# A change to a kernel

A Trainium2 kernel in raw Bass. Each change is traced through the code before it is run; then its result is given, and at the end why.

## The inputs

From the reference program:

~~~python
D_MODEL = 1024
BATCH = 1
SEQ = 512
DEPTH = 2
DEC_BATCH = 8
DEC_SEQ = 8
PAST_LEN = 4096
PAGE_SIZE = 128
N_AB = (DEPTH + 1) // 2
N_C = DEPTH // 2
D_A = D_MODEL // 2
POOL_WINDOWS = (2, 4, 8, 16)
N_POOL_GROUPS = len(POOL_WINDOWS)
POOL_GROUP = D_A // N_POOL_GROUPS
POOL_BUF = max(POOL_WINDOWS) - 1
D_B = D_MODEL // 2
CONV_K = 31
CONV_BUF = CONV_K - 1
D_C = D_MODEL
H_C = 8
CHUNK = 128
D_FF = 2816
FFN_K = 3
FFN_BUF = FFN_K - 1
EPS = 1e-6
kernel_name = "pool_conv_sgu_hybrid_step"
_drawn_inputs = setup_inputs
def setup_inputs(seed: int = 0) -> dict:
    key = jax.random.key(seed)
    ks = jax.random.split(key, 32)
    f32 = jnp.float32
    def nrm(k, shape, scale):
        return jax.random.normal(k, shape, f32) * scale
    return {
        "x_prompt": nrm(ks[0], (BATCH, SEQ, D_MODEL), 1.0),
        "x_sample": nrm(ks[1], (DEC_BATCH, DEC_SEQ, D_MODEL), 1.0),
        "state_pool": nrm(ks[2], (N_AB, DEC_BATCH, POOL_BUF, D_A), 1.0),
        "state_conv": nrm(ks[3], (N_AB, DEC_BATCH, CONV_BUF, D_B), 0.5),
        "state_ffn": nrm(ks[4], (DEPTH, DEC_BATCH, FFN_BUF, 2 * D_FF), 1.0),
        "mix_norm": 1.0 + nrm(ks[5], (DEPTH, D_MODEL), 0.02),
        "w_in_ab": nrm(ks[6], (N_AB, D_MODEL, D_A + 2 * D_B), D_MODEL ** -0.5),
        "pool_w": nrm(ks[7], (N_AB, N_POOL_GROUPS, POOL_GROUP, POOL_GROUP), POOL_GROUP ** -0.5),
        "pool_scale": 0.5 + nrm(ks[8], (N_AB, D_A), 0.05),
        "conv_w": nrm(ks[9], (N_AB, CONV_K, D_B), CONV_K ** -0.5),
        "conv_b": nrm(ks[10], (N_AB, D_B), 0.02),
        "conv_norm_g": 1.0 + nrm(ks[11], (N_AB, D_B), 0.02),
        "conv_norm_b": nrm(ks[12], (N_AB, D_B), 0.02),
        "w_out_ab": nrm(ks[13], (N_AB, D_A + D_B, D_MODEL), (D_A + D_B) ** -0.5),
        "w_in_c": nrm(ks[14], (N_C, D_MODEL, 2 * D_C), D_MODEL ** -0.5),
        "sgu_norm_g": 1.0 + nrm(ks[15], (N_C, D_C), 0.02),
        "sgu_norm_b": nrm(ks[16], (N_C, D_C), 0.02),
        "sgu_w": nrm(ks[17], (N_C, H_C, CHUNK, CHUNK), 0.5 * CHUNK ** -0.5),
        "sgu_bias": 1.0 + nrm(ks[18], (N_C, H_C, CHUNK), 0.1),
        "w_out_c": nrm(ks[19], (N_C, D_C, D_MODEL), D_C ** -0.5),
        "ffn_norm": 1.0 + nrm(ks[20], (DEPTH, D_MODEL), 0.02),
        "w_up": nrm(ks[21], (DEPTH, D_MODEL, 2 * D_FF), D_MODEL ** -0.5),
        "ffn_conv_w": nrm(ks[22], (DEPTH, FFN_K, 2 * D_FF), FFN_K ** -0.5),
        "ffn_conv_b": nrm(ks[23], (DEPTH, 2 * D_FF), 0.02),
        "w_down": nrm(ks[24], (DEPTH, D_FF, D_MODEL), D_FF ** -0.5),
        "final_norm": 1.0 + nrm(ks[25], (D_MODEL,), 0.02),
    }
def setup_inputs(seed=0):
    import zlib
    import numpy as np
    out = dict(_drawn_inputs(seed))
    spreads = {}
    factors = {'conv_b': 3.019,
     'conv_norm_g': 5.11,
     'conv_norm_b': 6.106,
     'sgu_norm_g': 23.207,
     'sgu_norm_b': 23.243,
     'ffn_conv_b': 3.2,
     'final_norm': 22.058,
     'pool_scale': 4.872,
     'ffn_norm': 2.768,
     'sgu_bias': 3.212}
    for name, (base, spread) in spreads.items():
        noise = np.random.default_rng([zlib.crc32(name.encode()), seed]).standard_normal(out[name].shape)
        drawn = base * np.exp(spread * noise) if base else spread * noise
        out[name] = __import__('jax').numpy.asarray(drawn.astype(out[name].dtype))
    for name, factor in factors.items():
        out[name] = (out[name] * factor).astype(out[name].dtype)
    return out
~~~

## The kernel

This version passes the check below. Parts that the changes do not touch are left out, as marked.

~~~python
from contextlib import ExitStack
import concourse.bass as bass
from concourse import mybir
F32 = mybir.dt.float32
F32R = mybir.dt.float32r
ALU = mybir.AluOpType
ACT = mybir.ActivationFunctionType
P = 128
PSUM_BANK = 512
WINDOWS = (2, 4, 8, 16)
def hybrid_trunk(nc, x, params, w_in_ab, pool_w, w_out_ab, w_in_c, w_out_c, w_up, w_down, gate_w, gate_bias,
                 gate_w_samples, pool_state, conv_state, ffn_state, state_pool, state_conv, y_prompt, y_sample,
                 pool_prompt, pool_old, pool_new, conv_prompt, conv_old, conv_new, sgu_v_prompt, sgu_v_sample,
                 ffn_rows):
    _, PR, D = y_prompt.shape
    NS, DS, _ = y_sample.shape
    SM = NS * DS
    T = PR + SM
    HALF = T // 2
    KD = D // P
    DH = D // 2
    KH = DH // P
    KF = w_down.shape[3] // P
    GROUPS = ((0, 8), (8, 8), (16, KF - 16))
# ... lines 25 to 31 stand in the diff
    CH = PR // P
    EPS = 1e-6
    RT = CH + 1
    U_IN0 = 0
    N_IN0 = 3 * KH
    U_OUT0 = U_IN0 + N_IN0
# ... lines 38 to 42 left out
    U_FFN = (U_FFN0, U_FFN1)
    N_UNITS = U_FFN1 + N_FFN
    U_GROUP = [sum(2 * n + KD for _, n in GROUPS[:g]) for g in range(len(GROUPS))]
    POOL_ORDER = tuple(reversed(range(KH)))
    PAIR_UNIT = (0, 3, 6, 9)
# ... lines 48 to 54 stand in the diff
    def tiles_of(u):
        if U_OUT0 <= u < U_FFN0:
            return KH
        for f in U_FFN:
            for b, (_, n) in zip(U_GROUP, GROUPS):
# ... lines 60 to 67 left out
    for name, n in param_tiles(KD, KH, KF, TAPS, FK):
# ... lines 69 to 72 left out
    GL = CB + PR + NS * (CB + DS)
    XL = PB + PR + NS * (PB + DS)
# ... lines 75 to 78 left out
    with ExitStack() as ctx:
        def sb(name, shape, dt=F32):
            return ctx.enter_context(nc.sbuf_tensor(name, shape, dt))
        def sem(name):
            return ctx.enter_context(nc.semaphore(name))
        ctx.enter_context(nc.allow_non_contiguous_dma(reason="small state rows"))
        X = sb("residual", [P, KD, T])
        xh = sb("x_hi", [P, KD, T], F32R)
        xl = sb("x_lo", [P, KD, T], F32R)
# ... lines 88 to 97 left out
        sq = sb("squares", [P, 2, T])
        sqacc = sb("squares_sum", [P, T])
# ... lines 100 to 106 left out
        arena = sb("arena", [P, ARENA])
# ... lines 108 to 117 left out
        conv_o = cut(0, KH, T)
# ... lines 119 to 126 left out
        glu = cut(XA0 + KH * XL, KH, GL)
# ... lines 128 to 144 left out
        block_w = cut(G0 + 2 * KD * P + T, KD, SM)[0:SM]
        PS = ctx.enter_context(nc.psum_tensor("psum", [P, 8, PSUM_BANK], F32))
        acc = lambda slot: PS[:, 2 * slot:2 * slot + 2, 0:HALF]
        S0, S1, M0, M1 = 4, 5, 6, 7
        halves = lambda v: v.rearrange("p (a t) -> p a t", a=2)
        smp = lambda v, n=DS: v.rearrange("p (s t) -> p s t", t=n)
        ld_x = [sem(f"ld_x{k}") for k in range(KD)]
        ld_p0, ld_par, ld_pw = sem("ld_p0"), sem("ld_par"), sem("ld_pool_w")
        ld_ps, ld_cs, ld_fs = sem("ld_pool_state"), sem("ld_conv_state"), sem("ld_ffn_state")
        ld_gw, ld_gb = sem("ld_gate_w"), sem("ld_gate_b")
        raw_ready = [sem("raw_ready0"), sem("raw_ready1")]
        hi_ready, lo_ready, unit_done, acc_free = sem("w_hi_ready"), sem("w_lo_ready"), sem("unit_done"), sem("acc_free")
        const_ready, ident_ready, corr_ready = sem("const_ready"), sem("ident_ready"), sem("corr_ready")
        states_ready = sem("states_ready")
        xh_ready, xl_ready = sem("xh_ready"), sem("xl_ready")
        sq_ready, sq_added = sem("sq_ready"), sem("sq_added")
        var_mm, std_ready, rinv_ready, diag_ready = sem("var_mm"), sem("std_ready"), sem("rinv_ready"), sem("diag_ready")
        bc_mm, rstd_ready = sem("bc_mm"), sem("rstd_ready")
# ... lines 163 to 168 stand in the diff
        pool_mm, hh_ready, h_lo_ready = sem("pool_mm"), sem("hh_ready"), sem("h_lo_ready")
        ya_read, ya_hi, ya_ready = sem("ya_read"), sem("ya_hi"), sem("ya_ready")
        mean_mm, cent_ready = sem("mean_mm"), sem("cent_ready")
        csq_ready, csq_added = sem("csq_ready"), sem("csq_added")
        cn_ready, cs_ready = sem("cn_ready"), sem("cs_ready")
        st_out = sem("st_out")
        tap0_ready, tap1_ready, tap_ready = sem("tap0_ready"), sem("tap1_ready"), sem("tap_ready")
        silu_ready, h_ready, pad_ready, stash_ready = sem("silu_ready"), sem("h_ready"), sem("pad_ready"), sem("stash_ready")
        st_ffn, gw_ready = sem("st_ffn"), sem("gate_w_ready")
        vsum = sem("vsum")
        vsq_ready, vsq_added = sem("vsq_ready"), sem("vsq_added")
        vn_ready, va_ready, v_T = sem("vn_ready"), sem("va_ready"), sem("v_T")
        vrow_ready, st_v, z_mm, zb_ready = sem("vrow_ready"), [sem("st_v0"), sem("st_v1")], sem("z_mm"), sem("zb_ready")
        uz_ready = sem("uz_ready")
        y_row_done = sem("y_row_done")
        xg_ready, y_T, yrow_ready, y_scaled, st_y = sem("xg_ready"), sem("y_T"), sem("yrow_ready"), sem("y_scaled"), sem("st_y")
        st_state = sem("st_state")
# ... lines 186 to 191 left out
        def _(sp):
            def load(slot, u, src):
                if not isinstance(u, int) or u >= 2:
                    sp.wait_ge(lo_ready, u - 1)
                sp.dma_start(w_raw[slot][:, 0:src.shape[1]], src).then_inc(raw_ready[slot], 16)
# ... lines 197 to 204 left out
            for k in range(KD):
                sp.dma_start(X[:, k, :], x[:, k, :]).then_inc(ld_x[k], 16)
# ... lines 207 to 211 left out
            for u in range(2, N_IN0):
                load(u % 2, U_IN0 + u, w_in_ab[u])
                if u == 3:
                    sp.dma_start(poolw[:, :, :], pool_w).then_inc(ld_pw, 16)
                    sp.dma_start(pool_old[:, :, :], state_pool[0, :, DS:PB, :]).then_inc(st_state, 16)
                    sp.dma_start(conv_old[:, :, :], state_conv[0, :, DS:CB, :]).then_inc(st_state, 16)
# ... lines 218 to 220 left out
            for layer in range(2):
# ... lines 222 to 224 left out
                for (t0, n), ub in zip(GROUPS, U_GROUP):
# ... lines 226 to 228 left out
            for n, r in enumerate((0, 2, CH)):
# ... lines 230 to 232 left out
                else:
                    sp.dma_start(ys_rows, y_rows[P - SM:P, CH, :]).then_inc(st_y, 16)
            sp.wait_ge(st_state, 16 * 2)
            sp.wait_ge(st_out, 16 * 4)
            sp.wait_ge(st_ffn, 16 * 2)
            sp.wait_ge(st_v[0], 16 * KD)
            sp.wait_ge(st_v[1], 16 * KD)
# ... lines 240 to 247 stand in the diff
                                                start=(first and n == 0), stop=(final and n == 2))
                return last
            def weights(u):
                pe.wait_ge(lo_ready, u + 1)
                if not isinstance(u, int) or u >= 2:
                    pe.wait_ge(acc_free, u - 1)
            def unit(q, u, nk, rh, rl, ready=None, base=0, middle=None, r0=0, order=None):
                weights(u)
                order = order or range(nk)
                for at, k in enumerate(order):
                    if ready is not None:
                        pe.wait_ge(ready, base + at + 1)
                    last = products(q, k, r0 + k, nk, rh, rl, at == 0, at == nk - 1)
                    if middle is not None and at == nk // 2:
                        middle()
                last.then_inc(unit_done, 1)
            def two_units(u, nk, rh, rl, ready, base):
                for q in range(2):
                    weights(u + q)
                    for k in range(nk - 1):
                        if q == 0:
                            pe.wait_ge(ready, base + k + 1)
                        products((u + q) % 4, k, k, nk, rh, rl, k == 0, False)
                pe.wait_ge(ready, base + nk)
                for q in range(2):
                    products((u + q) % 4, nk - 1, nk - 1, nk, rh, rl, False, True).then_inc(unit_done, 1)
            def row_sums(src, first=True, final=True, bank=S0, at=0):
                for r in range(RT):
                    lo = r * P if r < CH else T - P
                    last = nc.tensor.matmul(PS[:, bank, at + r:at + r + 1], src[:, lo:lo + P], ones[:, 0:1],
                                            start=(first and r == 0), stop=(final and r == RT - 1),
                                            skip_group_check=True)
                return last
            def spread(r):
                pe.wait_ge(diag_ready, r + 1)
                nc.tensor.matmul(PS[:, M0, 0:PR], ones[:, :], diag[:, 0:CH, :], start=True, stop=True)
                nc.tensor.matmul(PS[:, M1, 0:SM], ones[:, :], diag[:, CH, P - SM:P], start=True, stop=True)\
                    .then_inc(bc_mm, 1)
            def norm_sums(n, r, bank=S0, at=0):
                pe.wait_ge(sq_added, (KD - 1) * (n + 1))
# ... lines 288 to 312 stand in the diff
                if c:
                    pe.wait_ge(conv_whole, c)
                else:
                    pe.wait_ge(acc_free, U_IN0 + 3)
                for n in range(PE_TAPS):
                    k = V_TAPS + n
                    pe.wait_ge(tap_w_ready, PE_TAPS * c + n + 1)
                    last = nc.tensor.matmul(PS[:, S0, 0:PR], tap_w[:, n, :], glu[:, c, k:k + PR],
                                            start=(n == 0), stop=(n == PE_TAPS - 1))
                last.then_inc(conv_mm, 1)
            def pool_map(n, slot, free):
                pe.wait_ge(d_ready, n + 1)
                pe.wait_ge(acc_free, free)
# ... lines 326 to 332 left out
                nc.tensor.matmul(PS[:, 2 * slot, 0:SM], w, d_t[n][:, PR:T], start=True, stop=True).then_inc(pool_mm, 1)
            def conv_mean(c):
                for half in range(2):
                    last = nc.tensor.matmul(PS[:, M0 + half, 0:HALF], ones[:, :],
# ... lines 337 to 339 left out
            def in_units(*us):
                for u in us:
                    unit(u % 4, U_IN0 + u, KD, xh, xl)
# ... lines 343 to 345 left out
            pool_map(0, 0, U_IN0 + 7)
# ... lines 347 to 349 left out
            pool_map(1, 1, U_IN0 + 10)
# ... lines 351 to 353 left out
            pool_map(2, 0, U_IN0 + 11)
            conv_taps(3)
            pool_map(3, 1, U_IN0 + 12)
            pe.wait_ge(ya_read, 6)
            def ya_unit(m, middle=None):
                unit(m % 4, U_OUT0 + m, KH, hh, hl, ya_ready if m == 0 else None, 0, middle, order=POOL_ORDER)
# ... lines 360 to 365 stand in the diff
            ya_unit(1)
            ya_unit(2)
            ya_unit(3)
            pe.wait_ge(csq_added, KH - 1)
# ... lines 370 to 378 left out
            def plain_units(u0, nk, rh, rl, n):
                with pe.Fori(0, n // 4) as i:
                    for q in range(4):
                        unit(q, i * 4 + (u0 + q), nk, rh, rl)
# ... lines 383 to 408 left out
            def out_rows(j, m):
# ... lines 410 to 414 left out
                nc.tensor.transpose(PS[:, M1, 0:P], xg[:, j, T - P:T], ident[:, :]).then_inc(y_T, 1)
# ... lines 416 to 424 left out
            def v_turn(m):
# ... lines 426 to 432 left out
                nc.tensor.transpose(PS[0:SM, M1, 0:P], V[:, m, PR:T], ident[:, :]).then_inc(v_T, 1)
            def gate(m):
# ... lines 435 to 445 left out
            def v_mean():
                pe.wait_ge(vsum, KD - 1)
                for half in range(2):
                    last = nc.tensor.matmul(PS[:, S0 + half, 0:HALF], ones[:, :],
                                            sq[:, 0, half * HALF:(half + 1) * HALF], start=True, stop=True)
                last.then_inc(mean_mm, 1)
            def v_var():
                pe.wait_ge(vsq_added, KD - 1)
                pe.wait_ge(cent_ready, KH + KD)
                row_sums(sqacc).then_inc(var_mm, 1)
# ... lines 456 to 479 left out
            pe.wait_ge(sq_added, (KD - 1) * 4 + KD - 2)
            row_sums(sqacc, final=False)
            pe.wait_ge(sq_ready, KD * 5)
            row_sums(sq[:, 1, :], first=False).then_inc(var_mm, 1)
            out_rows(1, KD - 1)
        @block.scalar
        def _(act):
            act.dma_start(par[:, 0:NP0], params[:, 0:NP0]).then_inc(ld_p0, 16)
            def split(slot, u, pair, nk):
                act.wait_ge(raw_ready[slot % 2], (pair + 1) * 16)
                if not isinstance(u, int) or u >= 4:
                    act.wait_ge(unit_done, u - 3)
                nc.scalar.activation(w_hi[slot][:, 0:nk * P], w_raw[slot % 2][:, 0:nk * P], ACT.Copy).then_inc(hi_ready, 1)
            def split_n(u):
                if u < N_UNITS:
                    split(u % 4, u, u // 2, tiles_of(u))
# ... lines 496 to 498 left out
            def gain_hi(n, m, gname, gi):
                act.wait_ge(*((ld_x[m], 16) if n == 0 else (acc_free, X_FINAL[n] + m + 1)))
                nc.scalar.activation(xh[:, m, :], X[:, m, :], ACT.Identity, bias=0.0,
                                     scale=pcol(gname, gi)).then_inc(xh_ready, 1)
            def square(n, m, r):
                if m == 0:
                    if r:
                        act.wait_ge(var_mm, r)
                        act.wait_ge(bc_mm, r)
                    if n == 1:
# ... lines 509 to 514 stand in the diff
                act.wait_ge(var_mm, r + 1)
                nc.scalar.activation(std[:, :], PS[:, bank, at:at + RT], ACT.Sqrt, bias=eps[:, 0:1],
                                     scale=1.0 / width).then_inc(std_ready, 1)
            def take_rstd(r, dst):
                act.wait_ge(bc_mm, r + 1)
                nc.scalar.activation(dst[:, 0:PR], PS[:, M0, 0:PR], ACT.Copy)
                nc.scalar.activation(dst[:, PR:T], PS[:, M1, 0:SM], ACT.Copy).then_inc(rstd_ready, 1)
            def table_for(n, func):
                nc.scalar.activation(table[:, n:n + 1], eps[:, 0:1], func)
            act.wait_ge(const_ready, 2)
            table_for(0, ACT.Sqrt)
            act.wait_ge(ld_p0, 16)
            for m in range(KD):
                gain_hi(0, m, "mix_norm", m)
# ... lines 529 to 548 stand in the diff
                else:
                    act.wait_ge(ld_par, 16)
                    act.wait_ge(ident_ready, 1)
                for n in range(PE_TAPS):
# ... lines 553 to 559 stand in the diff
                g = POOL_ORDER[n]
                act.wait_ge(acc_free, U_IN0 + POOL_UNIT[n] + 1)
                new = smp(xa[:, g, PB + PR:XL], PB + DS)[:, :, PB:]
                nc.scalar.activation(d_t[n][:, 0:PR], xa[:, g, PB:PB + PR], ACT.Copy, scale=-float(WINDOWS[g]))
                nc.scalar.activation(smp(d_t[n][:, PR:T]), new, ACT.Copy, scale=-float(WINDOWS[g])).then_inc(wx_ready, 1)
                nc.scalar.activation(smp(new_x[:, g, :]), new, ACT.Copy).then_inc(new_packed, 1)
            def pool_hi(n, slot):
                g = POOL_ORDER[n]
                act.wait_ge(pool_mm, n + 1)
                if n == 0:
                    act.wait_ge(pool_scale_ready, 1)
                nc.scalar.activation(d_t[n][:, PR:T], PS[:, 2 * slot, 0:SM], ACT.Identity, bias=0.0,
                                     scale=pcol("pool_scale", g)).then_inc(ya_read, 1)
                nc.scalar.activation(d_t[n][:, 0:PR], PS[:, M0, 0:PR], ACT.Identity, bias=0.0,
# ... lines 574 to 589 stand in the diff
                    diagonals(u // 3 - 1)
                if u == 8:
                    pool_hi(0, 0)
                if u == 11:
                    pool_hi(1, 1)
            diagonals(3)
            window_x(3)
            table_for(1, ACT.Sqrt)
            pool_hi(2, 0)
            split_n(U_OUT0 + 3)
            pool_hi(3, 1)
            for c in range(KH):
                last = nc.scalar.activation(smp(new_glu[:, c, :]), smp(glu[:, c, CB + PR:GL], CB + DS)[:, :, CB:],
                                            ACT.Copy)
            last.then_inc(new_packed, 1)
            def states_out():
                act.wait_ge(new_packed, KH + 1)
                act.wait_ge(acc_free, U_IN0 + N_IN0)
# ... lines 608 to 610 left out
                act.dma_start(conv_prompt, glu[:, :, PR:PR + CB]).then_inc(st_out, 16)
                act.dma_start(conv_new, new_glu).then_inc(st_out, 16)
            def conv_square(c):
# ... lines 614 to 616 left out
                nc.scalar.activation(d_t[c], conv_o[:, c, :], ACT.Square).then_inc(csq_ready, 1)
            def conv_silu(c):
# ... lines 619 to 622 left out
                nc.scalar.activation(hh[:, KH + c, :], conv_o[:, c, :], ACT.Copy).then_inc(hh_ready, 1)
# ... lines 624 to 643 left out
            def ffn(layer):
                n = 2 * layer + 1
                r = (2, 5)[layer]
                for g, ((t0, nt), ub) in enumerate(zip(GROUPS, U_GROUP)):
# ... lines 648 to 656 left out
                    def step(i, ahead, before=None, start=False):
                        for j in range(2):
                            ahead(j)
                            if start and j == 0:
                                root(r, D)
                                take_rstd(r, rstd)
                            if j == 0 and before is not None:
                                product_hi(before)
                            act.wait_ge(acc_free, i * 2 + (u0 + j + 1))
                            act.wait_ge(pad_ready, (i + c0) * 2 + (j + 1))
                            ti = i + (t0 + j * KF)
                            nc.scalar.activation(cv[:, j, :], up[:, j, 0:CL], ACT.Identity,
                                                 bias=pcol("ffn_conv_b", ti + layer * 2 * KF),
                                                 scale=pcol("ffn_conv_w", ti + layer * FK * 2 * KF)).then_inc(tap0_ready, 1)
                            if j == 0:
                                act.wait_ge(tap_ready, (i + c0) * 2 + 1)
                                nc.scalar.activation(cv[:, 0, :], cv[:, 0, :], ACT.Silu).then_inc(silu_ready, 1)
# ... lines 674 to 736 left out
            def v_take(m):
# ... lines 738 to 743 left out
                nc.scalar.activation(v_rows[m % 2][0:SM, CH, :], PS[0:SM, M1, 0:P], ACT.Copy).then_inc(vrow_ready, 1)
                act.wait_ge(vrow_ready, 2 * m + 2)
                act.dma_start(sgu_v_prompt[0, 0, :, m * P:(m + 1) * P], v_rows[m % 2][:, CH - 1, :]).then_inc(st_v[m % 2], 16)
                act.dma_start(sgu_v_sample[0, :, :, m * P:(m + 1) * P].rearrange("s t p -> (s t) p"),
                              v_rows[m % 2][0:SM, CH, :]).then_inc(st_v[m % 2], 16)
# ... lines 749 to 789 left out
        def _(pool):
# ... lines 791 to 800 left out
            def split(slot, u, nk):
                pool.wait_ge(hi_ready, u + 1)
                nc.gpsimd.tensor_tensor(w_lo[slot][:, 0:nk * P], w_raw[slot % 2][:, 0:nk * P],
                                        w_hi[slot][:, 0:nk * P].bitcast(F32), ALU.subtract).then_inc(lo_ready, 1)
# ... lines 805 to 820 stand in the diff
            def windows(n):
                g = POOL_ORDER[n]
                pool.wait_ge(acc_free, U_IN0 + POOL_UNIT[n] + 1)
                if n == 0:
# ... lines 825 to 829 left out
                src, lo, width = xa[:, g, :], 0, 1
                for level in range(g + 1):
                    dst = pool_tmp[level % 2]
                    lo += width
                    nc.gpsimd.tensor_tensor(dst[:, lo:XL], src[:, lo:XL], src[:, lo - width:XL - width], ALU.add)\
# ... lines 835 to 840 left out
                nc.gpsimd.tensor_tensor(src[:, PB:PB + w - 1], src[:, PB:PB + w - 1], corr[:, c0:c0 + w - 1], ALU.mult)\
# ... lines 842 to 845 left out
                nc.gpsimd.tensor_tensor(d_t[n][:, 0:PR], src[:, PB:PB + PR], d_t[n][:, 0:PR], ALU.add)
                nc.gpsimd.tensor_tensor(smp(d_t[n][:, PR:T]), smp(src[:, PB + PR:XL], PB + DS)[:, :, PB:],
                                        smp(d_t[n][:, PR:T]), ALU.add).then_inc(d_ready, 1)
            def pool_lo(n):
                g = POOL_ORDER[n]
# ... lines 851 to 857 stand in the diff
                if u == 9:
                    pool_lo(0)
            windows(3)
            pool_lo(1)
            pool_lo(2)
            split_n(U_OUT0 + 3)
            pool_lo(3)
            for m in range(1, 2 * KD):
                split_n(U_OUT0 + m + 3)
            pool.wait_ge(st_out, 16 * 4)
            pool.wait_ge(xl_ready, 2 * KD)
            nc.gpsimd.memset(up[:, :, 0:FB], 0.0).then_inc(pads_zero, 1)
            def ffn(layer):
                for g, ((t0, nt), ub) in enumerate(zip(GROUPS, U_GROUP)):
# ... lines 872 to 879 left out
                    def step(i, ahead, start=False):
                        for j in range(2):
                            if start and layer == 0 and j == 0:
                                pool.wait_ge(ld_fs, 16)
                            if not (layer == 0 and start):
                                pool.wait_ge(tap_ready, (i + c0) * 2 + (j - 1))
                            pads(j, i)
                            ahead(j)
                            pool.wait_ge(acc_free, i * 2 + (u0 + j + 1))
                            ti = i + (t0 + j * KF)
                            dst = stash[:, :, ti:ti + 1] if isinstance(ti, int) else stash[:, :, bass.ds(ti, 1)]
                            nc.gpsimd.tensor_copy(dst[:, 0:FB, :].rearrange("p r o -> p (r o)"), up[:, j, PR:PR + FB])\
                                .then_inc(stash_ready, 1)
                            nc.gpsimd.tensor_copy(
                                dst[:, FB:, :].rearrange("p (s r) o -> p s (r o)", r=FB),
                                smp(up[:, j, FB + PR:UL], FB + DS)[:, :, DS:DS + FB]).then_inc(stash_ready, 1)
                    first = 0
                    if g == 0:
                        for e in range(2):
                            step(e, lambda j: split_n(u0 + 2 * e + j + 3), start=(e == 0))
                        first = 1
# ... lines 901 to 910 left out
            for m in range(KD):
                split_n(U_IN1 + m + 3)
                if m == 2:
# ... lines 914 to 916 left out
                    nc.gpsimd.affine_select(out=block_w, in_=block_w, compare_op=ALU.is_ge, fill=0.0, base=0,
                                            pattern=[[0, KD], [1, SM]], channel_multiplier=-1).then_inc(gw_ready, 1)
                if m == 1:
                    pool.wait_ge(acc_free, U_IN1 + 2)
                    pool.wait_ge(bc_mm, 4)
                    nc.gpsimd.tensor_tensor(sq[:, 0, :], V[:, 0, :], V[:, 1, :], ALU.add).then_inc(vsum, 1)
                elif m > 1:
                    pool.wait_ge(acc_free, U_IN1 + m + 1)
                    pool.wait_ge(vsum, m - 1)
                    nc.gpsimd.tensor_tensor(sq[:, 0, :], sq[:, 0, :], V[:, m, :], ALU.add).then_inc(vsum, 1)
# ... lines 927 to 929 left out
            pool.wait_ge(xl_ready, 4 * KD)
# ... lines 931 to 935 left out
        def _(dve):
            def x_lo(n, m, gname, gi):
                dve.wait_ge(xh_ready, KD * n + m + 1)
                nc.vector.scalar_tensor_tensor(out=xl[:, m, :], in0=X[:, m, :], scalar=pcol(gname, gi),
                                               in1=xh[:, m, :].bitcast(F32), op0=ALU.mult, op1=ALU.subtract)\
                    .then_inc(xl_ready, 1)
            def add_square(n, m):
                dve.wait_ge(sq_ready, KD * n + m + 1)
                if m > 1:
                    dve.wait_ge(sq_added, (KD - 1) * n + m - 1)
                nc.vector.tensor_tensor(sqacc[:, :], sqacc[:, :], sq[:, m % 2, :], ALU.add).then_inc(sq_added, 1)
            def residual(u, m):
                dve.wait_ge(unit_done, u + 1)
                nc.vector.tensor_tensor(halves(X[:, m, :]), acc(u % 2), halves(X[:, m, :]), ALU.add)\
                    .then_inc(acc_free, 1)
            def factors(r):
# ... lines 952 to 954 left out
                if r < 6:
                    for t in range(RT):
                        last = nc.vector.tensor_scalar(diag[:, t, :], ident[:, :], rinv[:, t:t + 1], None, ALU.mult)
                    last.then_inc(diag_ready, 1)
            def scaled(u, dst):
                dve.wait_ge(unit_done, u + 1)
                nc.vector.tensor_tensor(halves(dst), acc(u % 2), halves(rstd[:, :]), ALU.mult).then_inc(acc_free, 1)
            def scaled_padded(slot, u, dst, pad):
                dve.wait_ge(unit_done, u + 1)
                nc.vector.tensor_tensor(dst[:, pad:pad + HALF], PS[:, 2 * slot, 0:HALF], rstd[:, 0:HALF], ALU.mult)
                nc.vector.tensor_tensor(dst[:, pad + HALF:pad + PR], PS[:, 2 * slot + 1, 0:PR - HALF],
                                        rstd[:, HALF:PR], ALU.mult)
                n = NS * (pad + DS)
# ... lines 968 to 983 stand in the diff
            def make_glu(c):
                if c == 0:
                    dve.wait_ge(pads_zero, 2)
                    dve.wait_ge(states_ready, 2)
                    dve.wait_ge(ld_par, 16)
                a_t, g_t = ag[:, 2 * (c % 2), :], ag[:, 2 * (c % 2) + 1, :]
                dve.wait_ge(sig_ready, c + 1)
                nc.vector.tensor_tensor(glu[:, c, CB:CB + PR], a_t[:, 0:PR], g_t[:, 0:PR], ALU.mult)\
                    .then_inc(glu_ready, 1)
# ... lines 993 to 1065 stand in the diff
            for c in range(KH):
                nc.vector.scalar_tensor_tensor(out=halves(conv_o[:, c, :]), in0=PS[:, M0:M1 + 1, 0:HALF],
                                               scalar=-1.0 / DH, in1=halves(conv_o[:, c, :]), op0=ALU.mult,
                                               op1=ALU.add).then_inc(cent_ready, 1)
            residual(U_OUT0 + 1, 1)
            for c in (0, 2):
                dve.wait_ge(csq_ready, c + 2)
                nc.vector.tensor_tensor(d_t[c], d_t[c], d_t[c + 1], ALU.add).then_inc(csq_added, 1)
            dve.wait_ge(csq_added, 2)
            nc.vector.tensor_tensor(d_t[0], d_t[0], d_t[2], ALU.add).then_inc(csq_added, 1)
# ... lines 1076 to 1080 left out
            def conv_norm(c):
                nc.vector.tensor_tensor(conv_o[:, c, :], conv_o[:, c, :], rstd[:, :], ALU.mult).then_inc(cn_ready, 1)
# ... lines 1083 to 1097 left out
            for m in range(KD):
                dve.wait_ge(acc_free, U_OUT0 + m + 1)
# ... lines 1100 to 1103 left out
            def ffn(layer):
                n = 2 * layer + 1
                r = (2, 5)[layer]
                for g, ((t0, nt), ub) in enumerate(zip(GROUPS, U_GROUP)):
                    u0 = U_FFN[layer] + ub
                    c0 = layer * KF + t0
                    def product_lo(i):
# ... lines 1111 to 1117 left out
                        nc.vector.tensor_tensor(smp(lo_[:, PR:T]), smp(cv[:, 2, PR:PR + NS * (FB + DS)], FB + DS)[:, :, FB:],
                                                smp(hi_[:, PR:T].bitcast(F32)), ALU.subtract).then_inc(h_lo_ready, 1)
                    def step(i, before=None):
                        for j in range(2):
                            u = i * 2 + (u0 + j)
                            if layer or g or not isinstance(i, int) or i > 0:
                                dve.wait_ge(stash_ready, (i + c0) * 4 + (2 * j - 2))
                            scaled_padded(j, u, up[:, j, :], FB)
                            if j == 0 and before is not None:
                                product_lo(before)
                            dve.wait_ge(tap0_ready, (i + c0) * 2 + (j + 1))
                            ti = i + (t0 + j * KF)
                            for k in range(1, FK):
                                if k > 1:
                                    dve.wait_ge(tap1_ready, (i + c0) * 2 + (j + 1))
                                nc.vector.scalar_tensor_tensor(
                                    out=cv[:, j, :], in0=up[:, j, k:k + CL],
                                    scalar=pcol("ffn_conv_w", ti + (layer * FK + k) * 2 * KF), in1=cv[:, j, :],
                                    op0=ALU.mult, op1=ALU.add).then_inc(tap1_ready if k == 1 else tap_ready, 1)
                        dve.wait_ge(silu_ready, i + c0 + 1)
                        dve.wait_ge(tap_ready, (i + c0) * 2 + 2)
                        nc.vector.tensor_tensor(cv[:, 2, :], cv[:, 0, :], cv[:, 1, :], ALU.mult).then_inc(h_ready, 1)
# ... lines 1140 to 1181 left out
            def v_center(m):
                nc.vector.scalar_tensor_tensor(out=halves(V[:, m, :]), in0=PS[:, S0:S1 + 1, 0:HALF],
                                               scalar=-1.0 / D, in1=halves(V[:, m, :]), op0=ALU.mult,
                                               op1=ALU.add).then_inc(cent_ready, 1)
            def add_v_square(m):
# ... lines 1187 to 1189 left out
                nc.vector.tensor_tensor(sqacc[:, :], sqacc[:, :], sq[:, m % 2, :], ALU.add).then_inc(vsq_added, 1)
# ... lines 1191 to 1226 left out
            for n, r in enumerate((0, 2, CH)):
                if r < CH:
                    rows = y_rows[:, r, :]
                    nc.vector.tensor_scalar(rows, rows, rinv[:, r:r + 1], None, ALU.mult).then_inc(y_row_done, 1)
                else:
                    rows = y_rows[P - SM:P, CH, :]
                    nc.vector.tensor_scalar(rows, rows, rinv[P - SM:P, CH:CH + 1], None, ALU.mult).then_inc(y_row_done, 1)
def param_tiles(KD, KH, KF, TAPS, FK):
    return [("mix_norm", 2 * KD), ("ffn_norm", 2 * KD), ("final_norm", KD), ("pool_scale", KH), ("conv_b", KH),
            ("conv_norm_g", KH), ("conv_norm_b", KH), ("sgu_norm_g", KD), ("sgu_norm_b", KD), ("conv_w", TAPS * KH),
            ("ffn_conv_w", 2 * FK * 2 * KF), ("ffn_conv_b", 2 * 2 * KF)]
def kernel(**inputs):
# ... lines 1239 to 1245 left out
    kh = dh // P
    kf = a["w_down"].shape[1] // P
    taps, fk = a["conv_w"].shape[1], a["ffn_conv_w"].shape[1]
    pb, cb, fb = (a["state_pool"].shape[2], taps - 1, fk - 1)
    def columns(w, order):
        k, n = w.shape
# ... lines 1252 to 1258 stand in the diff
    tokens = np.concatenate([a["x_prompt"].reshape(pr, d), a["x_sample"].reshape(ns * ds, d)])
    gw = a["sgu_w"][0]
    samples = np.zeros((ns, ds, kd, ns, ds), np.float32)
    for s in range(ns):
        samples[s, :, :, s, :] = gw[:, :ds, :ds].transpose(2, 0, 1)
    arrays = {
        "x": tokens.reshape(pr + ns * ds, kd, P).transpose(2, 1, 0),
        "params": np.concatenate([a[name].reshape(-1, P) for name, _ in param_tiles(kd, kh, kf, taps, fk)]).T,
# ... lines 1267 to 1275 left out
        "gate_w_samples": samples.reshape(ns * ds, kd, ns * ds),
# ... lines 1277 to 1306 left out
~~~

## The check

Each version is built for the chip and then run in the instruction-level simulator with its race detector on. The run must end, and the outputs must be finite and agree with the reference within bounds. A version can fail by a data race, a semaphore race, a deadlock, NaN or inf, wrong values, a read of memory that it has not written, or a refusal by the build. The simulator fills memory that was never written with NaN and refuses most reads of bytes that still belong to an earlier tile.

## Change 1, to the kernel above

~~~diff
--- before.py
+++ after.py
@@ -25,7 +25,7 @@
     PB = state_pool.shape[2]
     CB = state_conv.shape[2]
     TAPS = CB + 1
-    PE_TAPS = 8
+    PE_TAPS = 10
     V_TAPS = TAPS - PE_TAPS
     FB = ffn_state.shape[3] // NS
     FK = FB + 1
@@ -48,7 +48,7 @@
     POOL_UNIT = (2, 5, 8, 11)
     IN0 = [None] * N_IN0
     for c, u in enumerate(PAIR_UNIT):
-        IN0[u], IN0[u + 1] = KH + c, 2 * KH + c
+        IN0[u], IN0[u + 1] = 2 * KH + c, KH + c
     for g, u in zip(POOL_ORDER, POOL_UNIT):
         IN0[u] = g
     assert KH == 4 and not any(u % 4 for u in (U_OUT0, U_FFN0, U_IN1, U_OUT1, U_FFN1, *U_GROUP))
@@ -163,6 +163,7 @@
         sig_ready, glu_ready = sem("sig_ready"), sem("glu_ready")
         conv_step, pads_zero = sem("conv_step"), sem("pads_zero")
         tap_w_ready, conv_mm, conv_whole = sem("tap_w_ready"), sem("conv_mm"), sem("conv_whole")
+        conv_samples = sem("conv_samples")
         new_packed = sem("new_packed")
         wx_ready, win_step, d_ready = sem("window_x_ready"), sem("win_step"), sem("d_ready")
         pool_scale_ready = sem("pool_scale_ready")
@@ -240,8 +241,10 @@
             sp.wait_ge(st_y, 16 * RT)
         @block.tensor
         def _(pe):
-            def products(q, k, r_at, nk, rh, rl, first, final, slot=None):
+            def products(q, k, r_at, nk, rh, rl, first, final, slot=None, lo=None):
                 for n, (w, r) in enumerate(((w_hi, rh), (w_hi, rl), (w_lo, rh))):
+                    if n == 2 and lo is not None:
+                        pe.wait_ge(lo_ready, lo + 1)
                     for half in range(2):
                         last = nc.tensor.matmul(PS[:, 2 * (q % 2 if slot is None else slot) + half, 0:HALF], w[q][:, k * P:(k + 1) * P],
                                                 r[:, r_at, half * HALF:(half + 1) * HALF],
@@ -288,25 +291,28 @@
                 if n == 0:
                     pe.wait_ge(const_ready, 1)
                 row_sums(sqacc, bank=bank, at=at).then_inc(var_mm, 1)
-            def first_products(k):
-                for q in range(2):
-                    if k == 0:
-                        weights(q)
-                    pe.wait_ge(xl_ready, k + 1)
-                    last = products(q, k, k, KD, xh, xl, k == 0, k == KD - 1)
-                    if k == KD - 1:
-                        last.then_inc(unit_done, 1)
+            def first_products(q, k):
+                if k == 0:
+                    pe.wait_ge(hi_ready, q + 1)
+                pe.wait_ge(xl_ready, k + 1)
+                last = products(q, k, k, KD, xh, xl, k == 0, k == KD - 1, lo=q if k == 0 else None)
+                if k == KD - 1:
+                    last.then_inc(unit_done, 1)
             def third_unit():
                 pe.wait_ge(lo_ready, U_IN0 + 3)
                 for k in range(KD):
-                    if k == 2:
+                    if k == 1:
                         norm_sums(0, 0, M1, P)
-                    if k == KD - 2:
+                    if k == 4:
                         spread(0)
                     last = products(2, k, k, KD, xh, xl, k == 0, k == KD - 1, 2)
                 last.then_inc(unit_done, 1)
-            for k in range(KD):
-                first_products(k)
+            for q in range(2):
+                for k in range(2):
+                    first_products(q, k)
+            for k in range(2, KD):
+                for q in range(2):
+                    first_products(q, k)
             third_unit()
             def conv_taps(c):
                 pe.wait_ge(glu_ready, 2 * c + 2)
@@ -360,6 +366,7 @@
             ya_unit(0)
             pe.wait_ge(ya_read, 2 * KH)
             pe.wait_ge(conv_whole, KH)
+            pe.wait_ge(conv_samples, KH)
             for c in range(KH):
                 last = conv_mean(c)
             last.then_inc(mean_mm, 1)
@@ -509,6 +516,9 @@
                         act.wait_ge(st_out, 16 * 4)
                 elif m >= 3:
                     act.wait_ge(sq_added, (KD - 1) * n + m - 2)
+                if n == 0 and m == 0:
+                    nc.scalar.activation(PS[:, M0:M1 + 1, 0:HALF], halves(X[:, m, :]), ACT.Square).then_inc(sq_ready, 1)
+                    return
                 dst = sqacc[:, :] if m == 0 else sq[:, m % 2, :]
                 nc.scalar.activation(dst, X[:, m, :], ACT.Square).then_inc(sq_ready, 1)
             def root(r, width, bank=S0, at=0):
@@ -529,20 +539,22 @@
                 if m < 2:
                     split_n(m)
                 square(0, m, 0)
-            split_n(2)
+                if m >= KD - 2:
+                    split_n(m - KD + 4)
             act.wait_ge(ld_ps, 16)
             for c in range(KH):
                 last = nc.scalar.activation(smp(xa[:, c, PB + PR:XL], PB + DS)[:, :, 0:PB], smp(pool_rows[:, c, :], PB),
                                             ACT.Copy)
             last.then_inc(states_ready, 1)
-            root(0, D, M1, P)
             act.wait_ge(ld_cs, 16)
             for c in range(KH):
                 last = nc.scalar.activation(smp(glu[:, c, CB + PR:GL], CB + DS)[:, :, 0:CB], smp(conv_rows[:, c, :], CB),
                                             ACT.Copy)
             last.then_inc(states_ready, 1)
+            root(0, D, M1, P)
+            table_for(1, ACT.Sigmoid)
             take_rstd(0, rstd)
-            split_n(3)
+            split_n(4)
             def diagonals(c):
                 if c:
                     act.wait_ge(conv_mm, c)
@@ -553,7 +565,7 @@
                     nc.scalar.activation(tap_w[:, n, :], ident[:, :], ACT.Copy,
                                          scale=pcol("conv_w", (TAPS - PE_TAPS + n) * KH + c)).then_inc(tap_w_ready, 1)
             def sigmoid(p):
-                act.wait_ge(acc_free, PAIR_UNIT[p] + 2)
+                act.wait_ge(acc_free, PAIR_UNIT[p] + 1)
                 gate_t = ag[:, 2 * (p % 2) + 1, :]
                 nc.scalar.activation(gate_t, gate_t, ACT.Sigmoid).then_inc(sig_ready, 1)
             def window_x(n):
@@ -574,16 +586,15 @@
                                      scale=pcol("pool_scale", g)).then_inc(ya_read, 1)
                 act.wait_ge(ya_read, 2 * n + 2)
                 nc.scalar.activation(hh[:, g, :], d_t[n], ACT.Copy).then_inc(ya_hi, 1)
+            sigmoid(0)
             diagonals(0)
             for g in range(KH):
                 last = nc.scalar.activation(pcol("pool_scale", g), pcol("pool_scale", g), ACT.Copy, scale=1.0 / WINDOWS[g])
             last.then_inc(pool_scale_ready, 1)
-            for u in range(1, N_IN0):
-                if u in (5, 8, 11):
+            for u in range(2, N_IN0):
+                if u - 1 in PAIR_UNIT:
                     sigmoid(u // 3)
                 split_n(u + 3)
-                if u == 1:
-                    sigmoid(0)
                 if u in (3, 6, 9):
                     window_x(u // 3 - 1)
                 if u in (6, 9):
@@ -805,16 +816,8 @@
             def split_n(u):
                 if u < N_UNITS:
                     split(u % 4, u, tiles_of(u))
-            def add_square(m):
-                pool.wait_ge(sq_ready, m + 1)
-                if m > 1:
-                    pool.wait_ge(sq_added, m - 1)
-                nc.gpsimd.tensor_tensor(sqacc[:, :], sqacc[:, :], sq[:, m % 2, :], ALU.add).then_inc(sq_added, 1)
-            split_n(0)
-            split_n(1)
-            for m in range(1, KD):
-                add_square(m)
-            split_n(2)
+            for u in range(4):
+                split_n(u)
             nc.gpsimd.memset(xa[:, :, 0:PB], 0.0).then_inc(pads_zero, 1)
             nc.gpsimd.memset(glu[:, :, 0:CB], 0.0).then_inc(pads_zero, 1)
             steps = [0]
@@ -851,7 +854,7 @@
                 pool.wait_ge(ya_hi, n + 1)
                 nc.gpsimd.tensor_tensor(hl[:, g, :], d_t[n], hh[:, g, :].bitcast(F32), ALU.subtract)\
                     .then_inc(ya_ready, 1)
-            for u in range(N_IN0):
+            for u in range(1, N_IN0):
                 split_n(u + 3)
                 if u in (3, 6, 9):
                     windows(u // 3 - 1)
@@ -968,16 +971,23 @@
                 nc.vector.tensor_tensor(smp(dst[:, pad + PR:pad + PR + n], pad + DS)[:, :, pad:],
                                         smp(PS[:, 2 * slot + 1, PR - HALF:HALF]), smp(rstd[:, PR:T]), ALU.mult)\
                     .then_inc(acc_free, 1)
+            squares_acc = PS[:, M0:M1 + 1, 0:HALF]
             for k in range(KD):
                 x_lo(0, k, "mix_norm", k)
+                if k:
+                    dve.wait_ge(sq_ready, k + 1)
+                    if k > 1:
+                        dve.wait_ge(sq_added, k - 1)
+                    nc.vector.tensor_tensor(halves(sqacc[:, :]) if k == KD - 1 else squares_acc, squares_acc,
+                                            halves(sq[:, k % 2, :]), ALU.add).then_inc(sq_added, 1)
             factors(0)
             dve.wait_ge(rstd_ready, 1)
             def evacuate(u):
                 if u in POOL_UNIT:
                     scaled_padded(2 if u == 2 else u % 2, U_IN0 + u, xa[:, IN0[u], :], PB)
                     return
-                gate = u not in PAIR_UNIT
-                p = PAIR_UNIT.index(u - gate)
+                gate = u in PAIR_UNIT
+                p = PAIR_UNIT.index(u if gate else u - 1)
                 if p >= 2:
                     dve.wait_ge(glu_ready, 2 * p - 2)
                 scaled(U_IN0 + u, ag[:, 2 * (p % 2) + gate, :])
@@ -993,73 +1003,82 @@
                 nc.vector.tensor_tensor(smp(glu[:, c, CB + PR:GL], CB + DS)[:, :, CB:], smp(a_t[:, PR:T]),
                                         smp(g_t[:, PR:T]), ALU.mult).then_inc(glu_ready, 1)
             steps_made = [0]
-            half_taps = (slice(0, PR // 2), slice(PR // 2, PR))
             def conv(c, first, end):
                 dve.wait_ge(glu_ready, 2 * c + 2)
                 if first == 0:
-                    behind.update(a=0, b=0, s=0)
-                def step(chain, out, k, acc, win, last):
+                    behind.update(p=0, s=0, r=0)
+                def step(chain, out, k, acc, win, last=False):
                     w = pcol("conv_w", k * KH + c)
                     if behind[chain]:
                         dve.wait_ge(conv_step, behind[chain])
                         ins = nc.vector.scalar_tensor_tensor(out=out if last else acc, in0=win, scalar=w, in1=acc,
                                                              op0=ALU.mult, op1=ALU.add)
+                    elif chain == "r":
+                        ins = nc.vector.tensor_scalar(acc, win, w, None, ALU.mult)
                     else:
                         ins = nc.vector.tensor_scalar(acc, win, w, pcol("conv_b", c), ALU.mult, ALU.add)
                     ins.then_inc(conv_step, 1)
                     steps_made[0] += 1
                     behind[chain] = steps_made[0]
-                def sample_step(k):
-                    step("s", smp(conv_o[:, c, PR:T]), k, smp(PS[:, M1, 0:SM]),
-                         smp(glu[:, c, CB + PR:GL], CB + DS)[:, :, k:k + DS], k == V_TAPS - 1)
+                new = smp(conv_o[:, c, PR:T])
+                samples = lambda k: smp(glu[:, c, CB + PR:GL], CB + DS)[:, :, k:k + DS]
                 for k in range(first, end):
-                    for n, (chain, cols) in enumerate(zip("ab", half_taps)):
-                        step(chain, conv_o[:, c, cols], k, PS[:, S1, cols],
-                             glu[:, c, k + cols.start:k + cols.stop], k == V_TAPS - 1)
-                        if n == 0 and k < PE_TAPS:
-                            sample_step(V_TAPS + k)
-                    sample_step(k)
-            behind = dict(a=0, b=0, s=0)
+                    last = k == V_TAPS - 1
+                    step("p", conv_o[:, c, 0:PR], k, PS[:, S1, 0:PR], glu[:, c, k:k + PR], last)
+                    step("s", new, k, smp(PS[:, M1, 0:SM]), samples(k), last)
+                    if k % 2:
+                        step("r", None, V_TAPS + k // 2, smp(PS[:, M1, SM:2 * SM]), samples(V_TAPS + k // 2))
+            behind = dict(p=0, s=0, r=0)
+            CONV_STEPS = V_TAPS + TAPS
+            assert V_TAPS // 2 == PE_TAPS
             def combine(c):
                 dve.wait_ge(conv_mm, c + 1)
                 dve.wait_ge(conv_step, CONV_STEPS * (c + 1))
                 nc.vector.tensor_tensor(conv_o[:, c, 0:PR], PS[:, S0, 0:PR], conv_o[:, c, 0:PR], ALU.add)\
                     .then_inc(conv_whole, 1)
-            CONV_STEPS = 2 * V_TAPS + TAPS
+            def combine_samples(c):
+                dve.wait_ge(conv_step, CONV_STEPS * (c + 1))
+                nc.vector.tensor_tensor(conv_o[:, c, PR:T], PS[:, M1, SM:2 * SM], conv_o[:, c, PR:T], ALU.add)\
+                    .then_inc(conv_samples, 1)
             evacuate(0)
             evacuate(1)
             evacuate(2)
             make_glu(0)
-            conv(0, 0, 9)
+            conv(0, 0, 7)
             evacuate(3)
-            conv(0, 9, 16)
+            conv(0, 7, 14)
             evacuate(4)
-            conv(0, 16, V_TAPS)
+            conv(0, 14, V_TAPS)
             make_glu(1)
-            conv(1, 0, 7)
+            combine_samples(0)
+            conv(1, 0, 5)
             combine(0)
-            conv(1, 7, 12)
+            conv(1, 5, 8)
             evacuate(5)
-            conv(1, 12, 18)
+            conv(1, 8, 14)
             evacuate(6)
-            conv(1, 18, 21)
+            conv(1, 14, 19)
             evacuate(7)
-            conv(1, 21, V_TAPS)
+            conv(1, 19, V_TAPS)
             make_glu(2)
-            conv(2, 0, 7)
+            combine_samples(1)
+            conv(2, 0, 5)
             combine(1)
+            conv(2, 5, 9)
             evacuate(8)
-            conv(2, 7, 14)
+            conv(2, 9, 15)
             evacuate(9)
-            conv(2, 14, 21)
+            conv(2, 15, 20)
             evacuate(10)
-            conv(2, 21, V_TAPS)
+            conv(2, 20, V_TAPS)
             make_glu(3)
-            conv(3, 0, 8)
+            combine_samples(2)
+            conv(3, 0, 9)
             combine(2)
-            conv(3, 8, 14)
+            conv(3, 9, 15)
             evacuate(11)
-            conv(3, 14, V_TAPS)
+            conv(3, 15, V_TAPS)
+            combine_samples(3)
             combine(3)
             residual(U_OUT0, 0)
             dve.wait_ge(mean_mm, 1)
@@ -1252,7 +1271,7 @@
         return w.reshape(k // P, P, n // P, P).transpose(2, 1, 0, 3)[list(order)].reshape(len(order), P, k)
     in0 = []
     for c, g in enumerate(reversed(range(kh))):
-        in0 += [kh + c, 2 * kh + c, g]
+        in0 += [2 * kh + c, kh + c, g]
     up_order = [t + j * kf for t in range(kf) for j in range(2)]
     c_order = [*range(kd, 2 * kd), *range(kd)]
     state = lambda v, rows: v[0].reshape(ns, rows, kh, P).transpose(3, 2, 0, 1).reshape(P, kh, ns * rows)
~~~

### Trace

1. Inventory, in diff order.
- `PE_TAPS` goes 8→10, so `V_TAPS` goes 23→21.
- `IN0` swaps each pair: the gate unit now comes before the value unit.
- New semaphore `conv_samples`.
- `products` gains `lo`. `first_products(q, k)` is reordered. `third_unit` puts `norm_sums` at k=1 and `spread` at k=4. There is a new PE wait on `conv_samples`.
- ACT: the first square goes to PSUM banks 6 and 7. Splits 2, 3 and 4 move, a Sigmoid table touch is added, and `sigmoid(p)` waits for `PAIR_UNIT[p] + 1` and moves earlier.
- Pool: the square adds are removed, and splits 0..3 then 4..14 remain.
- DVE: the square adds accumulate in `squares_acc`, `evacuate` swaps its gate test, the conv chains become p/s/r with a new M1 column range 64:128, and `combine_samples` and a new schedule appear.
- Host: `in0` order is swapped.

2. Sizes: KD=8, KH=4, PR=512, SM=64, T=576, HALF=288, N_IN0=12. Do the host order and the kernel order agree? The host emits `[2 * kh + c, kh + c, g]` for units 3c, 3c+1 and 3c+2. `PAIR_UNIT` is 0, 3, 6, 9 and `gate = u in PAIR_UNIT` gives 1 for unit 0, so gates land in `ag[:, 2*(p%2)+1]`, where `sigmoid` reads. Unit 1 gives index 0 with p=0. The values agree.

3. First products. (q=0,k=0) waits for hi_ready 1 and xl_ready 1, runs the two w_hi products, then waits for lo_ready 1 before w_lo. (0,1), (1,0) and (1,1) follow, then k=2..7 for both q. Banks 0,1 and 2,3 each start once, at k=0. At k=7 each increments unit_done. xl_ready follows xh_ready, so both operands are there.

4. Squares. ACT writes `PS[:, M0:M1 + 1, 0:HALF]` in fp32, with `sq_ready` 1. DVE k=1 waits for sq_ready 2 and adds sq[1]. k=2 waits for sq_added 1. k=7 waits for sq_added 6 and writes `sqacc`. Each add has one PSUM tensor input, which is legal. ACT m=3 overwrites sq[1] after sq_added 1, and m=7 after sq_added 5. The counts stay 8 and 7, so later bases hold.

5. Can PE disturb banks 6 and 7 while the sum lives there? `norm_sums(0, 0, M1, P)` waits for sq_added 7, whose add is the last reader. `spread(0)` waits for diag_ready 1, behind `std_ready`, which is behind ACT's read at M1 columns 128..132. The units use banks 0..5. Nothing collides.

6. Split counts. ACT: 0, 1, then 2 and 3 at m=6 and 7, 4 after `take_rstd`, u=2..11 gives 5..14, then 15. Pool: 0..3, u=1..11 gives 4..14, then 15. ACT split 4 waits for unit_done 1 before overwriting w_hi[0]. Pool split 4 waits for hi_ready 5, which is later still. SP load 4 waits for lo_ready 3. Both streams are complete.

7. Hang check. ACT m=7 needs sq_added 5, which comes from DVE and needs only ACT's earlier instructions. `third_unit` needs lo_ready 3, from Pool split 2, which waits for ACT split 2 at m=6. `spread` at k=4 waits for DVE, which does not wait for unit 2. `sigmoid(1)`, at u=4, needs acc_free 4, made by `evacuate(3)`. `sigmoid(3)`, at u=10, needs acc_free 10, from `evacuate(9)`, which stands after `make_glu(2)` and so after `sigmoid(2)` at u=7. No cycle in the printed lines. PE's exact order of units and `conv_taps` is left out.

8. Conv count. p has 21 steps, s has 21, and r at odd k 1..19 has 10: 52, and `CONV_STEPS = V_TAPS + TAPS` is 21+31=52. r handles taps 21..30 without bias, and the bias enters once through s. PE handles prompt taps 21..30. `combine_samples` reads M1 64:128 after conv_step 52(c+1), then increments conv_samples, which PE awaits at 4 before `conv_mean`.

9. Does the next channel's r chain overwrite M1 64:128 under `combine_samples`? Its first step is at k=1, after the p step of k=1 waited for the p step of k=0, issued after `combine_samples`. With in-order DVE completion that closes it. The allocation of `tap_w` is left out and cannot be judged.

10. Now the moved wait: `act.wait_ge(acc_free, PAIR_UNIT[p] + 1)`. It used to be +2, so sig_ready p+1 implied that both ag tiles of the pair were written. Now it implies only the gate tile. `make_glu` then does `dve.wait_ge(sig_ready, c + 1)` and reads `a_t`, written by DVE itself in `evacuate(PAIR_UNIT[c]+1)`. Does anything else order that read after the write?

11. c=0. DVE issues `evacuate(0)` (acc_free 1), `evacuate(1)` (writes `ag[:, 0]`, acc_free 2), `evacuate(2)` (waits for unit_done 3, then three instructions), then `make_glu(0)`. unit_done 3 comes from `third_unit`, whose printed waits are on lo_ready, sq_added, const_ready and diag_ready, never acc_free 2. ACT's sigmoid(0) waited for acc_free 1 only. pads_zero, states_ready and ld_par do not carry it either. No wait covers the completion of `evacuate(1)`.

12. c=1: after `evacuate(4)` comes `conv(0, 14, 21)`. Step k=15 waits for the step of k=14, issued after the evacuation, which orders it. c=2: after `evacuate(7)`, `conv(1, 19, 21)` has k=20 waiting for k=19, ordered too. c=3: after `evacuate(10)` only `conv(2, 20, 21)` runs. k=20 waits for the p and s steps of k=19, both issued before `evacuate(10)`, and r is absent at even k. sig_ready 4 carries acc_free 10, while the value tile is acc_free 11. Open again.

13. Does issue order on DVE suffice? The Trainium skill's VectorE page says the DRAIN does not make a same-engine read-after-write safe and that such a dependency is to be treated as needing a semaphore. It also measured that one intervening op removes the stale read, so silicon may well be right here. But the kernel waits on its own `conv_step` for each chain even with other chains' steps in between, and `conv` waits on DVE's own `glu_ready`. A detector that works by semaphore ordering has nothing for `ag[:, 0]`.

14. Weighing. Arithmetic, counts, PSUM ownership and progress hold in the printed lines. The fault is the unordered `a_t` read in `make_glu(0)`, met first and on every schedule, and again in `make_glu(3)`. The simulated values would probably be right, so the expected failure is a reported data race on `ag`. The remaining doubt is whether the detector accepts a same-engine dependency with intervening instructions.

Verdict before the run: it fails with a data race (chance of passing: 17 in 100).

### Result

The version failed with a data race.

~~~text
RaceCondition: Single-core race (core 0)
READ(arena) without proper synchronization with prior op WRITE(arena) which is DVE instruction #23, but this READ is only synchronized with DVE instructions through #22.
Prior Instruction I-10382 : DVE TensorTensor wait:S[unit_done]>=2 out=[dt.float32@arena_set+2304:[[14800, 128], [1, 576]]] in=[dt.float32@psum_set+1024:[[4096, 128], [512, 2], [1, 288]], dt.float32@rstd_set:[[576, 128], [1, 576]]] op=AluOpType.mult  update:S[acc_free]++1
Current Instruction I-10391 : DVE TensorTensor wait:S[sig_ready]>=1 out=[dt.float32@arena_set+10058:[[14800, 128], [1, 512]]] in=[dt.float32@arena_set+2304:[[14800, 128], [1, 512]], dt.float32@arena_set+2880:[[14800, 128], [1, 512]]] op=AluOpType.mult  update:S[glu_ready]++1
~~~

## Trying a fix

Steps 10, 11 and 14 found it. Prior I-10382, DVE #23, is `evacuate(1)` writing `ag[:, 0]` at `arena_set+2304`; current I-10391 reads it in `make_glu(0)`, with only `sig_ready>=1`, synchronized through #22. Step 12's `make_glu(3)` slips alike; one wait in `make_glu` serves every pair without delaying `sigmoid`.

~~~diff
--- before.py
+++ after.py
@@ -999,4 +999,5 @@
                 a_t, g_t = ag[:, 2 * (c % 2), :], ag[:, 2 * (c % 2) + 1, :]
                 dve.wait_ge(sig_ready, c + 1)
+                dve.wait_ge(acc_free, PAIR_UNIT[c] + 2)
                 nc.vector.tensor_tensor(glu[:, c, CB:CB + PR], a_t[:, 0:PR], g_t[:, 0:PR], ALU.mult)\
                     .then_inc(glu_ready, 1)
~~~

Value units 1, 4, 7 and 10 raise `acc_free` to 2, 5, 8 and 11, exactly `PAIR_UNIT[c] + 2`, so each value tile is complete before `make_glu` reads it. Each such `evacuate` is already issued before its `make_glu`, so the wait cannot hang. At c=0 `evacuate(2)` may raise the count further, but its increment follows the counted ones on the same engine. What remains is a second fault that the first one hid, perhaps in the new conv or split schedule; a pass is likelier. Chance of passing: 86 in 100.

The patched version passed the check.

The pass confirms that the added wait satisfies the check (the patched version was not run on a chip), and no second fault shows. By the code and the pages the wait only quiets the check: other DVE instructions stand between the write and the read with or without it. It keeps the earlier `sigmoid` and the whole change. What it adds is DVE waiting for its own earlier evacuations, redundant at c=1 and c=2, where `conv_step` already orders the read. The same line also serves `make_glu(3)`, a gap that no run tested alone.

## Why change 1 failed

The rule is the checker's: a read on the same engine as the write, here DVE, still needs a semaphore path to that write or an explicit drain between the two. Before the change the value tile came first and the sigmoid waited for `PAIR_UNIT[p] + 2`, so `sig_ready` covered both tiles. The Trainium skill's VectorE page does not count on the DRAIN for such a read, but it measured that one intervening DVE op removes the stale read; `evacuate(2)` puts three between.

On a chip. Only the checker objects to this; by the code and the pages no harm to the result on a chip follows (not run).

The trace in hindsight. The trace's forecast was right, and steps 10 and 11 decided it. The failing run settles step 14's doubt: intervening DVE instructions do not satisfy the detector. It stopped at c=0, so it does not show step 12's gap at `make_glu(3)`; the recount supports that gap, and the patched version closes it with its wait for acc_free 11. The absence of a hang in step 7 rested partly on the left-out PE order; the pass of the patched version supports it for the simulator.

To carry over. When two producers are swapped and another engine's wait is lowered to the first of them, check whether a later read on the producing engine relied on that engine's signal to cover the second. If so, and nothing else orders the read, it needs a semaphore wait that covers the write, or an explicit drain, for the checker, even on the same in-order queue.
